# Decoder layer with attention, mLSTM heads and a 64-expert routed mixture

A Trainium2 kernel in raw Bass, and a series of changes to it. Each change is traced through the code, then its result is given.

The kernel runs two 128-token streams through attention, mLSTM heads, a shared expert and 64 routed experts, with one instruction queue per engine and hand-placed semaphores. Most weights stream through ring, which the expert phase divides into four slots; the sync queue reloads a slot once e_filled and y_filled show that the matmuls have read it. Experts go in pairs: the tensor engine gathers tokens through bank[7] and bank[4], computes gate and up products in bank[6] and bank[7], writes down products to bank[4] and bank[5], and accumulates outputs in bank[0] to bank[3]. The scalar and vector engines evacuate those banks, and counts such as x_copied, y_hi, y_lo and c_used order the reuse. Each round takes up to 64 tokens per expert, and further rounds run when cnt is larger.

## The inputs

The reference program's inputs, by name, type and shape:

~~~text
x_prompt: float32 [1, 128, 1024]
x_sample: float32 [1, 128, 1024]
cache_attn_k: float32 [1, 1, 2, 128, 64]
cache_attn_v: float32 [1, 1, 2, 128, 64]
state_mlstm_c: float32 [1, 1, 2, 4, 128, 128]
state_mlstm_n: float32 [1, 1, 2, 4, 128]
state_mlstm_m: float32 [1, 1, 2, 4]
c: float32 [1, 1024]
c_ctx: float32 [1024]
w_mod: float32 [1, 1024, 6144]
b_mod: float32 [1, 6144]
norm1_w: float32 [1, 1024]
norm2_w: float32 [1, 1024]
w_in: float32 [1, 1024, 2832]
q_norm_w: float32 [1, 64]
k_norm_w: float32 [1, 64]
b_gates: float32 [1, 2, 2, 4]
m_norm_w: float32 [1, 512]
w_out: float32 [1, 1024, 1024]
router_w: float32 [1, 1024, 64]
router_bias: float32 [1, 64]
w_gate: float32 [1, 64, 1024, 256]
w_up: float32 [1, 64, 1024, 256]
w_down: float32 [1, 64, 256, 1024]
ws_gate: float32 [1, 1024, 256]
ws_up: float32 [1, 1024, 256]
ws_down: float32 [1, 256, 1024]
~~~

## The kernel

This version passes the check below. Parts that the changes do not touch are left out, as marked.

~~~python
from contextlib import ExitStack
import numpy as np
import concourse.bass as bass
from concourse import mybir
F32 = mybir.dt.float32
F32R = mybir.dt.float32r
I32 = mybir.dt.int32
ALU = mybir.AluOpType
ACT = mybir.ActivationFunctionType
AX = mybir.AxisListType
P = 128
NST = 2
D = 1024
KD = D // P
NH, NKV, DH = 8, 2, 64
GQ = NH // NKV
NM, DM = 4, 128
NE, TOPK, NG, TOPG = 64, 8, 8, 4
GE = NE // NG
FE = 256
JF = FE // P
GRID_W = 64
EPS = 1e-6
NEG = -1e30
ROUTED_SCALE = 2.5
THETA = 10000.0
QA, KA, VA, GT, QM, KM, VM, OM = 0, 512, 640, 768, 784, 1296, 1808, 2320
PIN = 2832
CHUNKS = [(0, 512), (512, 272), (784, 512), (1296, 512), (1808, 512), (2320, 512)]
HEADS = [[0, 2, 4, 6, 1, 3, 5, 7], [0, 2, 1, 3, 4, 6, 5, 7]]
ROWS = 40
CAP = 64
ROUNDS = NST * P // CAP
EW = KD * FE
SLOT = 3 * EW
NSLOT = 4
CH = 4096
def build(nc, t, o, overflow_at=CAP):
    ctx = ExitStack()
    with ctx:
        early = ExitStack()
        late = ExitStack()
        def sb(name, shape, dt=F32, where=ctx):
            return where.enter_context(nc.sbuf_tensor(name, shape, dt))
        def sem(name):
            return ctx.enter_context(nc.semaphore(name))
        def bc(ap, axis, shape):
            return ap.unsqueeze(axis).to_broadcast(shape)
        bank = [ctx.enter_context(nc.psum_tensor(f"bank{b}", [P, 512], F32)) for b in range(8)]
# ... lines 50 to 77 left out
        def claim(name):
            if before[name]:
                nc.tensor.wait_ge(drained[where[name]], before[name])
            return bank[where[name]]
        def complete(name, ins):
            ins.then_inc(filled[where[name]], 1)
        def product(eng, name):
            eng.wait_ge(filled[where[name]], fills[name])
            return bank[where[name]]
        def drain(name, ins):
            ins.then_inc(drained[where[name]], 1)
        def evacuated(eng, name):
            eng.wait_ge(drained[where[name]], drains[name])
# ... lines 91 to 205 left out
        state_out = sem("state_out")
        h_ms, h_sd, o_sig, hm_ready = sem("h_ms"), sem("h_sd"), sem("o_sig"), sem("hm_ready")
        gb_ready, gb_used = sem("gb_ready"), sem("gb_used")
        x1_ready = sem("x1_ready")
        score_ready, chosen_ready, posm_ready, cnt_ready = (
# ... lines 211 to 213 left out
        out_done = sem("out_done")
        gu_loaded = [sem(f"gu_loaded{s}") for s in range(NSLOT)]
        dn_loaded = [sem(f"dn_loaded{s}") for s in range(NSLOT)]
        one_ready, one_used = sem("one_ready"), sem("one_used")
        x_filled = [sem(f"xe_filled{i}") for i in range(2)]
        x_copied = [sem(f"xe_copied{i}") for i in range(2)]
        t_filled, t_copied = sem("t_filled"), sem("t_copied")
        e_filled, e_silu, e_act = sem("e_filled"), sem("e_silu"), sem("e_act")
        y_filled, y_hi, y_lo = sem("y_filled"), sem("y_hi"), sem("y_lo")
        c_used, all_done, final_ready = sem("c_used"), sem("all_done"), sem("final_ready")
        seen = {"dve": 0, "act": 0, "pool": 0}
        def then_wait(eng, key, s, ins):
            seen[key] += 1
            ins.then_inc(s, 1)
            eng.wait_ge(s, seen[key])
        def chunk(c, *dims):
            return ring[:, (c % 4) * CH:(c % 4 + 1) * CH]
# ... lines 231 to 243 left out
        N_LOADS = len(loads)
# ... lines 245 to 250 left out
        def expert_tiles(s):
            base = s * SLOT
            return (ring[:, base:base + EW].rearrange("p (k f) -> p k f", k=KD),
                    ring[:, base + EW:base + 2 * EW].rearrange("p (k f) -> p k f", k=KD),
                    ring[:, base + 2 * EW:base + 3 * EW].rearrange("p (j n) -> p j n", j=JF))
# ... lines 256 to 260 left out
        def _(sp):
            def chunk_free(i):
                if isinstance(last_use[i], str):
                    product(sp, last_use[i])
                else:
                    sp.wait_ge(chunk_used, last_use[i])
            def load_chunk(i):
                if i >= 4:
                    chunk_free(i - 4)
                for src, off, w in loads[i]:
                    kk, n = src.shape[1], src.shape[2]
                    dst = chunk(i)[:, 0:kk * w].rearrange("p (k n) -> p k n", k=kk)[:, :, off:off + n]
                    sp.dma_start(dst, src).then_inc(chunk_loaded[i % 4], 16)
            for i in range(10):
                load_chunk(i)
            sp.dma_start(wout, t["w_out"][0].rearrange("(k p) n -> p k n", p=P)).then_inc(wout_loaded, 16)
            for i in range(10, N_LOADS):
                load_chunk(i)
            def load_gate_up(s, e):
                sp.dma_start(ring[:, s * SLOT:s * SLOT + EW], gate_dram[e]).then_inc(gu_loaded[s], 16)
                sp.dma_start(ring[:, s * SLOT + EW:s * SLOT + 2 * EW], up_dram[e]).then_inc(gu_loaded[s], 16)
            def load_down(s, e):
                sp.dma_start(ring[:, s * SLOT + 2 * EW:(s + 1) * SLOT], down_dram[e]).then_inc(dn_loaded[s], 16)
            for i in range(N_LOADS - 4, N_LOADS):
                chunk_free(i)
            for s in range(2):
                load_gate_up(s, s)
                load_down(s, s)
            product(sp, "y1_1")
            sp.wait_ge(state_out, 16 * 6)
            sp.wait_ge(drained[where["y1_1"]], drains["y1_1"])
            sp.wait_ge(x1_ready, 4)
            sp.dma_start(ws[:, 0:EW], t["ws_gate"][0].rearrange("(p k) f -> p (k f)", k=KD)).then_inc(ws_loaded, 16)
            sp.dma_start(ws[:, EW:2 * EW], t["ws_up"][0].rearrange("(p k) f -> p (k f)", k=KD)).then_inc(ws_loaded, 16)
            sp.dma_start(ws[:, 2 * EW:3 * EW], t["ws_down"][0].rearrange("(p j) n -> p (j n)", j=JF)).then_inc(ws_loaded, 16)
            for s in range(2, NSLOT):
                load_gate_up(s, s)
                load_down(s, s)
            def refill(e0, done):
                for s in range(0, NSLOT, 2):
                    for j in range(2):
                        sp.wait_ge(e_filled, done + (s + j + 1))
                        load_gate_up(s + j, e0 + (s + j))
                    sp.wait_ge(y_filled, done + (s + 2))
                    for j in range(2):
                        load_down(s + j, e0 + (s + j))
            with sp.Fori(0, NE // NSLOT - 1) as g:
                refill(g * NSLOT + NSLOT, g * NSLOT)
            sp.wait_ge(cnt_ready, 1)
            cnt = sp.value_load(cint[0:1, 0:1], min_val=0, max_val=NST * P)
            for r in range(1, ROUNDS):
                with sp.If(cnt > r * overflow_at):
                    with sp.Fori(0, NE // NSLOT) as g:
                        refill(g * NSLOT, g * NSLOT + (r * NE - NSLOT))
            sp.wait_ge(final_ready, 4)
            sp.dma_start(o["y_prompt"][0], outb[:, 0, :]).then_inc(out_done, 16)
            sp.dma_start(o["y_sample"][0], outb[:, 1, :]).then_inc(out_done, 16)
            sp.wait_ge(out_done, 32)
        @block.gpsimd
        def _(pool):
            def chain(ins):
                then_wait(pool, "pool", pool_done, ins)
            chain(pool.memset(ident[:, :], 0.0))
            pool.affine_select(out=ident[:, :], in_=ident[:, :], compare_op=ALU.not_equal, fill=1.0, base=0,
                               pattern=[[-1, P]], channel_multiplier=1).then_inc(consts, 1)
            pool.memset(grow[:, :, :], 0.0).then_inc(grow_zero, 1)
            pool.memset(ones[:, :], 1.0).then_inc(consts, 1)
            pool.dma_start(wqk[:, 0, :], t["q_norm_w"][0].partition_broadcast(P)).then_inc(qk_loaded, 16)
            pool.dma_start(wqk[:, 1, :], t["k_norm_w"][0].partition_broadcast(P)).then_inc(qk_loaded, 16)
            pool.dma_start(rope[:, :, :], t["rope"]).then_inc(qk_loaded, 16)
            for j in range(2):
                pool.dma_start(kdup[:, 1, :, j, :], t["cache_attn_k"][0, 0].rearrange("h t d -> t h d")).then_inc(qk_loaded, 16)
            pool.dma_start(vcache[:, :, :], t["cache_attn_v"][0, 0].rearrange("h t d -> t h d")).then_inc(qk_loaded, 16)
            pool.dma_start(bg[:, :, :, :].rearrange("p a b c -> p (a b c)"),
                           t["b_gates"][0].rearrange("a b c -> (a b c)").partition_broadcast(P)).then_inc(ml_loaded, 16)
            chain(pool.memset(m0[:, :], NEG))
            for d in range(2):
                pool.dma_start(m0[32 * d + NM:32 * d + 2 * NM, :],
# ... lines 339 to 360 left out
            pool.iota(iota[:, :], [[1, CAP]], base=0, channel_multiplier=0,
                      allow_small_or_imprecise_dtypes=True).then_inc(late_consts, 1)
            pool.wait_ge(kout_ready, 1)
            pool.dma_start(o["new_attn_k"][0, 0].rearrange("h t d -> t h d"),
                           proj[:, 0, KA:VA].rearrange("p (h d) -> p h d", h=NKV)).then_inc(state_out, 16)
            pool.dma_start(o["new_attn_v"][0, 0].rearrange("h t d -> t h d"),
                           proj[:, 0, VA:GT].rearrange("p (h d) -> p h d", h=NKV)).then_inc(state_out, 16)
            pool.wait_ge(rows_in, 1)
            for d in range(2):
                pool.dma_start(o["new_mlstm_m"][0, 0, d].rearrange("(h a) -> h a", a=1),
                               mlast[32 * d:32 * d + NM, 1:2]).then_inc(state_out, 16)
            for n in range(2):
                evacuated(pool, f"g1_{n}")
            product(pool, "pv1")
            pool.wait_ge(late_consts, 2)
            pool.wait_ge(const_masks, 4)
            for s in range(NST):
                pool.partition_broadcast(gb[:, s, :], grow[32 * s:32 * s + 1, 0, :]).then_inc(gb_ready, 1)
                pool.wait_ge(gb_ready, s + 1)
            for n in range(2):
                evacuated(pool, f"c{n}")
            pool.dma_start(o["new_mlstm_c"][0, 0].rearrange("a h d e -> d (a h) e"), cst[:, :, :]).then_inc(state_out, 16)
            evacuated(pool, "nT")
            pool.dma_start(o["new_mlstm_n"][0, 0].rearrange("a h d -> (a h) d"), nst[:, :]).then_inc(state_out, 16)
            pool.wait_ge(x1_ready, 4)
            for n in range(2):
                evacuated(pool, f"g2_{n}")
            for s in range(NST):
                pool.partition_broadcast(gb[:, s, :], grow[32 * s:32 * s + 1, 1, :]).then_inc(gb_ready, 1)
                pool.wait_ge(gb_ready, 3 + s)
            pool.wait_ge(state_out, 16 * 6)
            pool.dma_start(rw[:, :, :], t["router_w"][0].rearrange("(p k) e -> p k e", k=KD)).then_inc(rt_loaded, 16)
            pool.dma_start(rb[:, :], t["router_bias"][0].partition_broadcast(P)).then_inc(rt_loaded, 16)
            chain(pool.memset(tri[:, :, :], 1.0))
            pool.affine_select(out=tri[:, :, :], in_=tri[:, :, :], compare_op=ALU.is_gt, fill=0.0, base=0,
                               pattern=[[1, NG], [-1, NG]], channel_multiplier=0).then_inc(late_consts, 1)
            pool.memset(posm[:, :, :], -1.0).then_inc(late_consts, 1)
            pool.memset(gate[:, :, :], 0.0).then_inc(late_consts, 1)
        @block.tensor
        def _(pe):
            mm = nc.tensor.matmul
            def chunk_ready(i):
                pe.wait_ge(chunk_loaded[i % 4], need[i])
            def mod_columns(name, first):
                ps = claim(name)
                for i in range(4):
                    chunk_ready(first + i)
                    q, a = i // 2, i % 2
                    w = chunk(first + i).rearrange("p (k n) -> p k n", k=4)
                    for k in range(KD):
                        for kk in range(4):
                            ins = mm(ps[:, (q * KD + k) * 2:(q * KD + k) * 2 + 2], w[:, kk, k::KD],
                                     csil[:, 4 * a + kk, 0::32], start=(i == 0 and k == 0 and kk == 0),
                                     stop=(a == 1 and kk == 3), skip_group_check=True)
                    if i < 3:
                        ins.then_inc(chunk_used, 1)
                    else:
                        ins.then_inc(filled[where[name]], 1)
            def mod_rows(name, first):
                ps = [claim(f"{name}_{n}") for n in range(2)]
                for a in range(2):
                    chunk_ready(first + a)
                    w = chunk(first + a).rearrange("p (k n) -> p k n", k=4)
                    for n in range(2):
                        for kk in range(4):
                            ins = mm(ps[n][0:33, :], csil[:, 4 * a + kk, :], w[:, kk, 512 * n:512 * n + 512],
                                     start=(a == 0 and kk == 0), stop=(a == 1 and kk == 3))
                        if a == 1:
# ... lines 429 to 431 left out
            def transpose_tokens(prefix, ready, count):
                pe.wait_ge(ready, count)
                for b in range(4):
                    ps = claim(f"{prefix}{b}")
                    for k in range(4):
                        ins = nc.tensor.transpose(ps[:, k * P:k * P + P], xnv[:, b % 2, 4 * (b // 2) + k, :], ident[:, :])
                    complete(f"{prefix}{b}", ins)
            def project(c):
                lo, w = CHUNKS[c]
                chunk_ready(4 + c)
                wv = chunk(4 + c)[:, 0:KD * w].rearrange("p (k n) -> p k n", k=KD)
                for s in range(NST):
                    ps = claim(f"pj{c}_{s}")
                    for k in range(KD):
                        ins = mm(ps[:, 0:w], hT[:, k, s * P:s * P + P], wv[:, k, :], start=(k == 0), stop=(k == KD - 1))
                    complete(f"pj{c}_{s}", ins)
            def qk_transposes(s):
# ... lines 449 to 461 left out
            def scores(s):
# ... lines 463 to 466 left out
                for i, h in enumerate(HEADS[s]):
# ... lines 468 to 470 left out
                    r = (h % 2) * DH
                    ins = mm(ps[:, (i % per) * nk:(i % per + 1) * nk], qT[r:r + DH, h // 2, :],
                             kT[r:r + DH, h // GQ, 0:s + 1, :].rearrange("p a k -> p (a k)"), start=True, stop=True)
                    if i % per == per - 1:
                        complete(name, ins)
# ... lines 476 to 485 left out
            def attend(s):
# ... lines 487 to 489 left out
                for g in range(NKV):
                    for par in range(2):
                        for kb in range(s + 1):
                            v = proj[:, s, VA + g * DH:VA + g * DH + DH] if kb == 0 else vcache[:, g, :]
                            i = HEADS[s].index(g * GQ + par)
                            ins = mm(ps[par * DH:par * DH + DH, g * 256:g * 256 + 256], v,
                                     ptT[:, kb, i:i + 2, :], start=(kb == 0), stop=(kb == s))
                complete(f"pv{s}", ins)
            def m_transposes(s):
                for name, off in (("qm", QM), ("km", KM)):
                    evacuated(pe, f"pj{2 if name == 'qm' else 3}_{s}")
                    ps = claim(f"{name}{s}")
                    for h in range(NM):
                        ins = nc.tensor.transpose(ps[:, h * P:h * P + P], proj[:, s, off + h * DM:off + h * DM + DM], ident[:, :])
                    complete(f"{name}{s}", ins)
            def m_scores(s):
                evacuated(pe, f"qm{s}")
                evacuated(pe, f"km{s}")
                ps = claim(f"st{s}")
                for h in range(NM):
                    ins = mm(ps[:, h * P:h * P + P], kmT[:, h, :], qmT[:, h, :], start=True, stop=True)
                complete(f"st{s}", ins)
            def m_max_rows(s):
                if s == 0:
                    pe.wait_ge(const_masks, 4)
                for d in range(2):
                    ps = claim(f"bm{s}_{d}")
                    for h in range(NM):
                        ins = mm(ps[:, h * P:h * P + P], sel[:, 8 * d + 4 * s + h, :], rows[:, 4, :], start=True, stop=True)
                    complete(f"bm{s}_{d}", ins)
# ... lines 520 to 537 left out
            def m_state():
                for d in range(2):
                    ps = claim(f"c{d}")
                    for h in range(NM):
                        ins = mm(ps[:, h * DM:h * DM + DM], kw[:, d, h, :], proj[:, 0, VM + h * DM:VM + h * DM + DM],
                                 start=True, stop=True)
                    complete(f"c{d}", ins)
            def m_initial():
                for d in range(2):
                    ps = claim(f"in_{d}")
                    for h in range(NM):
                        ins = mm(ps[:, h * DM:h * DM + DM], qmT[:, h, :], c0[:, d * NM + h, :], start=True, stop=True)
                    complete(f"in_{d}", ins)
            def m_out_transposes(s):
                pe.wait_ge(hm_ready, s + 1)
                ps = claim(f"hm{s}")
                for h in range(NM):
                    ins = nc.tensor.transpose(ps[:, h * P:h * P + P], hs[:, s, h * DM:h * DM + DM], ident[:, :])
                complete(f"hm{s}", ins)
# ... lines 557 to 624 left out
            for s in range(NST):
                for k in range(KD):
                    ins = mm(ps[:, s * NE:(s + 1) * NE], hT[:, k, s * P:s * P + P], rw[:, k, :],
                             start=(k == 0), stop=(k == KD - 1))
            complete("rt", ins)
# ... lines 630 to 636 left out
            for name, off in (("sg", 0), ("su", EW)):
                ps = claim(name)
                w = ws[:, off:off + EW].rearrange("p (k f) -> p k f", k=KD)
                for j in range(JF):
                    for k in range(KD):
                        ins = mm(ps[:, j * 256:(j + 1) * 256], w[:, k, j::JF], hT[:, k, :], start=(k == 0), stop=(k == KD - 1))
                complete(name, ins)
            pe.wait_ge(chosen_ready, 1)
            ps = claim("pos")
            mm(ps[:, 0:NE], before_tok[:, :], chosen[:, 0, :], start=True, stop=True)
            mm(ps[:, NE:2 * NE], ones[:, :], chosen[:, 0, :], start=True, stop=False)
            mm(ps[:, NE:2 * NE], before_tok[:, :], chosen[:, 1, :], start=False, stop=True)
            mm(ps[:, 2 * NE:3 * NE], ones[:, :], chosen[:, 0, :], start=True, stop=False)
            ins = mm(ps[:, 2 * NE:3 * NE], ones[:, :], chosen[:, 1, :], start=False, stop=True)
            complete("pos", ins)
            acc = [[bank[0], bank[1]], [bank[2], bank[3]]]
            pe.wait_ge(sact_ready, 1)
            evacuated(pe, "rt")
# ... lines 655 to 658 left out
            for s in range(NST):
                for n in range(2):
                    for j in range(JF):
                        mm(acc[s][n][:, :], sact[:, j, s * P:s * P + P], wd[:, j, 512 * n:512 * n + 512],
                           start=(j == 0), stop=False, skip_group_check=True)
            def gather(half, pair_no):
                if half == 0:
                    pe.wait_ge(one_ready, pair_no + 1)
                    pe.wait_ge(posm_ready, 1)
                ps = bank[7] if half == 0 else bank[4]
                for k in range(4):
                    kk = 4 * half + k
                    for i, (s, h) in enumerate(((0, hhi), (0, hlo), (1, hhi), (1, hlo))):
                        ins = mm(ps[:, k * P:k * P + P], h[:, s, kk, :], pone[:, s, :, :].rearrange("p a b -> p (a b)"), start=(i == 0), stop=(i == 3))
                ins.then_inc(x_filled[half], 1)
            def slots_to_tokens(e, pair_no):
                pe.wait_ge(one_ready, pair_no + 1)
                for s in range(NST):
                    nc.tensor.transpose(bank[6][:, s * P:s * P + P],
                                        pone_f(s), ident[:, :])
                for s in range(NST):
                    ins = mm(bank[6][:, 256:258], pone_f(s), gate[:, s, bass.ds(e, 2)], start=(s == 0), stop=(s == 1))
                ins.then_inc(t_filled, 1)
            def pone_f(s):
                return pone[:, s, :, :].rearrange("p a b -> p (a b)").bitcast(F32)
            def pair(par, e, n_pair, n_gather, n_load):
                for j in range(2):
                    slot = 2 * par + j
                    wg, wu, _ = expert_tiles(slot)
                    pe.wait_ge(gu_loaded[slot], n_load * 32 + 32)
                    if j == 0:
                        pe.wait_ge(x_copied[0], n_gather + 1)
                        pe.wait_ge(x_copied[1], n_gather + 1)
                        pe.wait_ge(t_copied, n_gather + 1)
                    for g, w in enumerate((wg, wu)):
                        for f in range(JF):
                            off = (g * JF + f) * CAP
                            for k in range(KD):
                                ins = mm(bank[6 + j][:, off:off + CAP], w[:, k, f::JF], xe[:, k, j * CAP:(j + 1) * CAP],
                                         start=(k == 0), stop=(k == KD - 1))
                    ins.then_inc(e_filled, 1)
                for n in range(2):
                    for j in range(2):
                        slot = 2 * par + j
                        wdn = expert_tiles(slot)[2]
                        if n == 0:
                            pe.wait_ge(dn_loaded[slot], n_load * 16 + 16)
                            pe.wait_ge(e_act, n_pair * 2 + (j + 1))
                        for f in range(JF):
                            ins = mm(bank[4 + n][j * CAP:(j + 1) * CAP, :], act_e[:, j, f, :],
                                     wdn[:, f, 512 * n:512 * n + 512], start=(f == 0), stop=(f == JF - 1))
                    ins.then_inc(y_filled, 1)
                slots_to_tokens(e + 2, n_gather + 1)
                gather(0, n_gather + 1)
                for n in range(2):
                    pe.wait_ge(y_hi, n_pair * 2 + (n + 1))
                    pe.wait_ge(y_lo, n_pair * 2 + (n + 1))
                    for s in range(NST):
                        for y in (yhi, ylo):
                            ins = mm(acc[s][n][:, :], ptone[:, par, s * P:s * P + P], y[:, n, :],
                                     start=False, stop=False, skip_group_check=True)
                    if n == 0:
                        gather(1, n_gather + 1)
                ins.then_inc(c_used, 1)
            def all_pairs(r):
                if r == 0:
                    pe.wait_ge(hhi_ready, 1)
                    evacuated(pe, "hb1_1")
                    evacuated(pe, "sg")
                    evacuated(pe, "su")
                    evacuated(pe, "pos")
                else:
                    pe.wait_ge(t_copied, r * (NE // 2 + 1))
                    pe.wait_ge(x_copied[0], r * (NE // 2 + 1))
                    pe.wait_ge(x_copied[1], r * (NE // 2 + 1))
                slots_to_tokens(0, r * (NE // 2 + 1))
                gather(0, r * (NE // 2 + 1))
                gather(1, r * (NE // 2 + 1))
                with pe.Fori(0, NE // 4) as it:
                    for par in range(2):
                        done = it * 2 + par
                        pair(par, it * 4 + 2 * par, done + r * (NE // 2), done + r * (NE // 2 + 1), it + r * (NE // 4))
                pe.wait_ge(c_used, (r + 1) * (NE // 2))
            all_pairs(0)
            pe.wait_ge(cnt_ready, 1)
            cnt = pe.value_load(cint[0:1, 0:1], min_val=0, max_val=NST * P)
            for r in range(1, ROUNDS):
                with pe.If(cnt > r * overflow_at):
                    all_pairs(r)
            pe.sem_inc(all_done, 1)
        @block.scalar
        def _(act):
            A = nc.scalar.activation
            act.dma_start(ccol[:, 0, :], t["c_ctx"].rearrange("(p k) -> p k", k=KD)).then_inc(c_loaded, 16)
            act.dma_start(ccol[:, 1, :], t["c"][0].rearrange("(p k) -> p k", k=KD)).then_inc(c_loaded, 16)
            act.dma_start(xt[:, 0, :], t["x_prompt"][0]).then_inc(x_loaded, 16)
            act.dma_start(xt[:, 1, :], t["x_sample"][0]).then_inc(x_loaded, 16)
            act.dma_start(bcol[:, :, :], t["b_mod"][0].rearrange("(j p k) -> p j k", j=6, k=KD)).then_inc(col_loaded, 16)
            act.dma_start(ncol[:, 0, :], t["norm1_w"][0].rearrange("(p k) -> p k", k=KD)).then_inc(col_loaded, 16)
            act.dma_start(ncol[:, 1, :], t["norm2_w"][0].rearrange("(p k) -> p k", k=KD)).then_inc(col_loaded, 16)
            act.wait_ge(c_loaded, 32)
            A(cexp[:, :, :], ccol[:, :, :], ACT.Exp, scale=-1.0).then_inc(c_exp, 1)
            def token_norm(i):
                for s in range(NST):
                    if i == 1:
                        act.wait_ge(x1_ready, 2 * (s + 1))
                    A(xnv[:, s, :, :], xt[:, s, :], ACT.Square, accum_out=ss[:, i, s:s + 1]).then_inc(sq_ready, 1)
                act.wait_ge(ms_ready, i + 1)
                A(rstd[:, i, :], ss[:, i, :], ACT.Sqrt).then_inc(sd_ready, 1)
            def layer_input(prefix, a, b):
                for n in (1, 3):
                    ps = product(act, f"{prefix}{n}")
                    for i in range(4):
                        k = 4 * (n // 2) + i
                        ins = A(hT[:, k, P:2 * P], ps[:, i * P:i * P + P], ACT.Identity,
                                bias=b[:, 0, k, 1:2], scale=a[:, k, 1:2])
                    drain(f"{prefix}{n}", ins)
            def copy_out(name, dst, cols_=slice(0, 512), src_shape=None, **kw_):
                ps = product(act, name)
                src = ps[:, cols_]
                if src_shape:
                    src = src.rearrange(*src_shape[0], **src_shape[1])
                drain(name, A(dst, src, ACT.Copy, **kw_))
# ... lines 782 to 785 left out
            def proj_out(c):
                lo, w = CHUNKS[c]
                copy_out(f"pj{c}_1", proj[:, 1, lo:lo + w], slice(0, w))
            def softmax_exp(s):
                nk = (s + 1) * P
                per = 512 // nk
                for h in range(NH):
# ... lines 793 to 795 left out
                    if s == 1 and h == 0:
                        for b in range(2):
                            evacuated_pt0()
                    ins = A(pw[:, h * nk:(h + 1) * nk], bank[where[name]][:, (h % per) * nk:(h % per + 1) * nk], ACT.Exp,
                            bias=mx[:, s, h:h + 1], scale=DH ** -0.5, accum_out=rs[:, s, h:h + 1])
                    if h % per == per - 1:
                        drain(name, ins)
                act.wait_ge(drained[where[f"s{s}_{NH // per - 1}"]], drains[f"s{s}_{NH // per - 1}"])
                act.sem_inc(p_exp, 1)
            def evacuated_pt0():
                act.wait_ge(filled[where["pt0_1"]], fills["pt0_1"])
            proj_out(0)
            proj_out(1)
            act.wait_ge(qk_ms, 1)
            A(rsq[:, :], ssq[:, :], ACT.Sqrt).then_inc(qk_sd, 1)
            proj_out(2)
            act.wait_ge(qk_ms, 2)
            A(rsq[:, :], ssq[:, :], ACT.Sqrt).then_inc(qk_sd, 1)
            act.wait_ge(lf_abs, 1)
            A(rows[:, 1, :], rows[:, 1, :], ACT.Exp, scale=-1.0).then_inc(lf_exp, 1)
# ... lines 816 to 835 left out
            def decay_exp(s):
                for d in range(2):
                    act.wait_ge(dlog_ready, 2 * s + d + 1)
                    A(dec[:, d, :, :], dec[:, d, :, :], ACT.Exp).then_inc(dexp_ready, 1)
            decay_exp(0)
            act.wait_ge(filled[where["pv0"]], fills["pv0"])
            for b in (0, 1):
                copy_out(f"pt1_{b}", ptT[:, 0, 4 * b:4 * b + 4, :].rearrange("p a b -> p (a b)"))
            copy_out("pv1", hT[:, 0:4, P:2 * P], slice(0, 512), (("p (a b) -> p a b",), dict(a=4)))
            copy_out("qm1", qmT[:, :, :].rearrange("p a b -> p (a b)"))
            act.wait_ge(d_ready, 2)
            copy_out("st1", stS[:, :, :].rearrange("p a b -> p (a b)"))
            def head_root(s):
                act.wait_ge(h_ms, s + 1)
                A(hss[:, 1, :], hss[:, 0, :], ACT.Sqrt).then_inc(h_sd, 1)
            for s in range(NST):
                evacuated(act, f"pj5_{s}")
                A(og[:, s, :], og[:, s, :], ACT.Sigmoid).then_inc(o_sig, 1)
            head_root(0)
            for d in range(2):
                copy_out(f"c{d}", cst[:, NM * d:NM * d + NM, :].rearrange("p a b -> p (a b)"))
            decay_exp(1)
            for d in range(2):
                ps = product(act, f"in_{d}")
                for h in range(NM):
                    ins = A(kw[:, d, h, :], ps[:, h * DM:h * DM + DM], ACT.Copy,
                            scale=cols[:, 3, 32 * d + NM + h:32 * d + NM + h + 1])
                drain(f"in_{d}", ins)
            head_root(1)
            for s in range(NST):
                ps = product(act, f"hm{s}")
                drain(f"hm{s}", A(hT[:, 4:8, s * P:s * P + P], ps[:, :].rearrange("p (a b) -> p a b", a=4), ACT.Copy))
            token_norm(1)
            layer_input("x2T", acol2, modc2)
            ps = product(act, "rt")
            A(sc[:, :, :].rearrange("p s e -> p (s e)"), ps[:, 0:2 * NE], ACT.Sigmoid).then_inc(score_ready, 1)
            act.wait_ge(score_ready, 1)
            act.sem_inc(drained[where["rt"]], 1)
            for s in range(NST):
                for a in range(2):
                    ps = product(act, f"hb{s}_{a}")
                    drain(f"hb{s}_{a}", A(hhi[:, s, 4 * a:4 * a + 4, :], ps[:, :].rearrange("p (a b) -> p a b", a=4), ACT.Copy))
            ps = product(act, "sg")
            drain("sg", A(ssil[:, :, :], ps[:, :].rearrange("p (a b) -> p a b", a=JF), ACT.Silu))
            def pair(par, n_pair, n_gather):
                for j in range(2):
                    act.wait_ge(e_filled, n_pair * 2 + (j + 1))
                    A(sil[:, j, :], bank[6 + j][:, 0:JF * CAP], ACT.Silu).then_inc(e_silu, 1)
                for n in range(2):
                    act.wait_ge(y_filled, n_pair * 2 + (n + 1))
                    A(yhi[:, n, :], bank[4 + n][:, :], ACT.Copy, scale=gslot[:, par:par + 1]).then_inc(y_hi, 1)
                act.wait_ge(x_filled[0], n_gather + 2)
                A(xe[:, 0:4, :], bank[7][:, :].rearrange("p (a b) -> p a b", a=4), ACT.Copy).then_inc(x_copied[0], 1)
            def all_pairs(r):
                n_g = r * (NE // 2 + 1)
                act.wait_ge(x_filled[0], n_g + 1)
                A(xe[:, 0:4, :], bank[7][:, :].rearrange("p (a b) -> p a b", a=4), ACT.Copy).then_inc(x_copied[0], 1)
                with act.Fori(0, NE // 4) as it:
                    for par in range(2):
                        done = it * 2 + par
                        pair(par, done + r * (NE // 2), done + n_g)
            evacuated(act, "pos")
            all_pairs(0)
            act.wait_ge(cnt_ready, 1)
            cnt = act.value_load(cint[0:1, 0:1], min_val=0, max_val=NST * P)
            for r in range(1, ROUNDS):
                with act.If(cnt > r * overflow_at):
                    all_pairs(r)
        @block.vector
        def _(dve):
            V = nc.vector
            def chain(ins):
                then_wait(dve, "dve", dve_done, ins)
            chain(V.memset(csil[:, :, :], 0.0))
            dve.wait_ge(c_exp, 1)
# ... lines 911 to 914 left out
            def token_norm(i):
                dve.wait_ge(sq_ready, 2 * (i + 1))
                V.tensor_scalar(ss[:, i, :], ss[:, i, :], 1.0 / D, EPS, ALU.mult, ALU.add).then_inc(ms_ready, 1)
                dve.wait_ge(sd_ready, i + 1)
                chain(V.reciprocal(rstd[:, i, :], rstd[:, i, :]))
                for s in range(NST):
                    V.tensor_scalar(xnv[:, s, :, :], xt[:, s, :].rearrange("t (p k) -> t k p", k=KD),
                                    rstd[:, i, s:s + 1], None, ALU.mult).then_inc(xn_ready, 1)
# ... lines 923 to 943 left out
            def proj_out(c):
                lo, w = CHUNKS[c]
                ps = product(dve, f"pj{c}_0")
                drain(f"pj{c}_0", V.tensor_copy(proj[:, 0, lo:lo + w], ps[:, 0:w]))
            def qk_norm(s):
# ... lines 949 to 962 left out
                if s == 0:
                    V.sem_inc(kout_ready, 1)
                else:
                    sw = sq[:, :].rearrange("p (h a j f) -> p (h a) j f", a=2, j=2, f=16)
# ... lines 967 to 979 left out
            def gate_rows():
                ps = product(dve, "gatesT")
                V.tensor_copy(rows[:, 0, :], ps[0:ROWS, 0:P])
                drain("gatesT", V.tensor_copy(rows[:, 2, :], ps[0:ROWS, P:2 * P]))
                evacuated(dve, "gatesT")
                V.scalar_tensor_tensor(out=rows[:, 1, :], in0=rows[:, 2, :], scalar=-1.0, in1=rows[:, 2, :],
                                       op0=ALU.mult, op1=ALU.max).then_inc(lf_abs, 1)
# ... lines 987 to 1013 left out
            def softmax_norm(s):
                nk = (s + 1) * P
                dve.wait_ge(p_exp, s + 1)
                chain(V.reciprocal(rr[:, s, :], rs[:, s, :]))
                pv = pw[:, 0:NH * nk].rearrange("p (h k) -> p h k", k=nk)
                V.tensor_tensor(pv, pv, bc(rr[:, s, :], 2, [P, NH, nk]), ALU.mult).then_inc(p_ready, 1)
            def copy_out(name, dst, **kw_):
                ps = product(dve, name)
                drain(name, V.tensor_copy(dst, ps[:, :]))
# ... lines 1023 to 1036 left out
            def decay_scores(s):
                evacuated(dve, f"st{s}")
                for d in range(2):
                    dve.wait_ge(dexp_ready, 2 * s + d + 1)
                    V.tensor_tensor(dec[:, d, :, :], dec[:, d, :, :], stS[:, :, :], ALU.mult).then_inc(d_ready, 1)
            def heads_out(s):
# ... lines 1043 to 1079 left out
                chain(V.tensor_reduce(hss[:, 0, :], tmp, AX.X, ALU.add))
                V.tensor_scalar(hss[:, 0, :], hss[:, 0, :], 1.0 / DM, EPS, ALU.mult, ALU.add).then_inc(h_ms, 1)
                dve.wait_ge(h_sd, s + 1)
                chain(V.reciprocal(hss[:, 1, :], hss[:, 1, :]))
                chain(V.tensor_tensor(out, out, bc(hss[:, 1, :], 2, [P, NM, DM]), ALU.mult))
                chain(V.tensor_tensor(hs[:, s, :], hs[:, s, :], mw[:, :], ALU.mult))
                V.tensor_tensor(hs[:, s, :], hs[:, s, :], og[:, s, :], ALU.mult).then_inc(hm_ready, 1)
            def add_row(name, g):
                for n in range(2):
                    ps = product(dve, f"{name}_{n}")
                    ins = V.tensor_tensor(grow[0:33, g, 512 * n:512 * n + 512], ps[0:33, :],
                                          grow[0:33, g, 512 * n:512 * n + 512], ALU.add)
                    drain(f"{name}_{n}", ins)
# ... lines 1093 to 1168 left out
            dve.wait_ge(cm_loaded, 48)
            dve.wait_ge(o_sig, 1)
            heads_out(0)
            decay_logs(1)
# ... lines 1173 to 1175 left out
            drain("nT", V.tensor_copy(nst[:, :], ps[0:NH, 0:P]))
            dve.wait_ge(o_sig, 2)
            heads_out(1)
            dve.wait_ge(gb_ready, 2)
            for s in range(NST):
                for n in range(2):
# ... lines 1182 to 1241 left out
            def one_hots(e):
                pv = posm[:, bass.ds(e, 2), :]
                V.tensor_tensor(pone[:, :, :, :].rearrange("p s e c -> p e s c"), bc(iota[:, :], 1, [P, 4, CAP]).rearrange("p (a b) c -> p a b c", a=2),
                                bc(pv, 3, [P, 2, NST, CAP]), ALU.is_equal).then_inc(one_ready, 1)
# ... lines 1246 to 1251 left out
            def turned(par):
                V.tensor_copy(ptone[:, par, :], bank[6][:, 0:256])
                V.tensor_copy(gslot[0:CAP, par:par + 1], bank[6][0:CAP, 256:257])
                V.tensor_copy(gslot[CAP:P, par:par + 1], bank[6][CAP:P, 257:258]).then_inc(t_copied, 1)
            def gathered(n):
                dve.wait_ge(x_filled[1], n)
                V.tensor_copy(xe[:, 4:8, :], bank[4][:, :].rearrange("p (a b) -> p a b", a=4)).then_inc(x_copied[1], 1)
            def pair(par, e, n_pair, n_gather):
                dve.wait_ge(x_filled[1], n_gather + 1)
                one_hots(e + 2)
                for j in range(2):
                    dve.wait_ge(e_silu, n_pair * 2 + (j + 1))
                    V.tensor_tensor(act_e[:, j, :, :].rearrange("p a b -> p (a b)"),
                                    bank[6 + j][:, JF * CAP:2 * JF * CAP],
                                    sil[:, j, :], ALU.mult).then_inc(e_act, 1)
                for n in range(2):
                    dve.wait_ge(y_hi, n_pair * 2 + (n + 1))
                    V.scalar_tensor_tensor(out=ylo[:, n, :], in0=bank[4 + n][:, :], scalar=gslot[:, par:par + 1],
                                           in1=yhi[:, n, :].bitcast(F32), op0=ALU.mult, op1=ALU.subtract).then_inc(y_lo, 1)
                dve.wait_ge(t_filled, n_gather + 2)
                turned(1 - par)
                gathered(n_gather + 2)
            def all_pairs(r):
                n_g = r * (NE // 2 + 1)
                if r:
                    dve.wait_ge(one_ready, n_g)
                    chain_free = V.tensor_scalar(posm[:, :, :], posm[:, :, :], -float(CAP), None, ALU.add)
                    chain_free.then_inc(posm_ready, 1)
                    dve.wait_ge(posm_ready, r + 1)
                    dve.wait_ge(x_filled[1], n_g)
                    one_hots(0)
                dve.wait_ge(t_filled, n_g + 1)
                if r:
                    dve.wait_ge(c_used, r * (NE // 2))
                turned(0)
                gathered(n_g + 1)
                with dve.Fori(0, NE // 4) as it:
                    for par in range(2):
                        done = it * 2 + par
                        pair(par, it * 4 + 2 * par, done + r * (NE // 2), done + n_g)
            all_pairs(0)
            cnt = dve.value_load(cint[0:1, 0:1], min_val=0, max_val=NST * P)
            for r in range(1, ROUNDS):
                with dve.If(cnt > r * overflow_at):
                    all_pairs(r)
            dve.wait_ge(all_done, 1)
            dve.wait_ge(gb_ready, 4)
            for s in range(NST):
                for n in range(2):
# ... lines 1301 to 1303 left out
_OUTS = [("y_prompt", (1, P, D)), ("y_sample", (1, P, D)), ("new_attn_k", (1, 1, NKV, P, DH)),
# ... lines 1305 to 1316 left out
def kernel(**inputs):
# ... lines 1318 to 1323 left out
    for name, value in inputs.items():
        a = np.ascontiguousarray(value)
        arrays[f"in_{name}"] = a
        t[name] = nc.dram_tensor(f"in_{name}", a.shape, mybir.dt.from_np(a.dtype), kind="ExternalInput").ap()
    for name, shape in _OUTS:
        o[name] = nc.dram_tensor(f"out_{name}", shape, F32, kind="ExternalOutput").ap()
# ... lines 1330 to 1333 left out
~~~

## The check

Each version is built for the chip and then run in the instruction-level simulator with its race detector on. The run must end, and the outputs must be finite and agree with the reference within bounds. A version can fail by a data race (a PSUM bank conflict among them), a semaphore race, a deadlock, NaN or inf, wrong values, a read of memory that it has not written, or a refusal by the build. The simulator fills memory that was never written with NaN and refuses most reads of bytes that still belong to an earlier tile.

## Change 1, to the kernel above

~~~diff
--- before.py
+++ after.py
@@ -296,22 +296,22 @@
             for s in range(2, NSLOT):
                 load_gate_up(s, s)
                 load_down(s, s)
-            def refill(e0, done):
+            def refill(g, done):
                 for s in range(0, NSLOT, 2):
                     for j in range(2):
                         sp.wait_ge(e_filled, done + (s + j + 1))
-                        load_gate_up(s + j, e0 + (s + j))
+                        load_gate_up(s + j, g * NSLOT + (s + j))
                     sp.wait_ge(y_filled, done + (s + 2))
                     for j in range(2):
-                        load_down(s + j, e0 + (s + j))
-            with sp.Fori(0, NE // NSLOT - 1) as g:
-                refill(g * NSLOT + NSLOT, g * NSLOT)
+                        load_down(s + j, g * NSLOT + (s + j))
+            with sp.Fori(1, NE // NSLOT) as g:
+                refill(g, (g - 1) * NSLOT)
             sp.wait_ge(cnt_ready, 1)
             cnt = sp.value_load(cint[0:1, 0:1], min_val=0, max_val=NST * P)
             for r in range(1, ROUNDS):
                 with sp.If(cnt > r * overflow_at):
                     with sp.Fori(0, NE // NSLOT) as g:
-                        refill(g * NSLOT, g * NSLOT + (r * NE - NSLOT))
+                        refill(g, g * NSLOT + (r * NE - NSLOT))
             sp.wait_ge(final_ready, 4)
             sp.dma_start(o["y_prompt"][0], outb[:, 0, :]).then_inc(out_done, 16)
             sp.dma_start(o["y_sample"][0], outb[:, 1, :]).then_inc(out_done, 16)
@@ -728,9 +728,7 @@
                     evacuated(pe, "su")
                     evacuated(pe, "pos")
                 else:
-                    pe.wait_ge(t_copied, r * (NE // 2 + 1))
-                    pe.wait_ge(x_copied[0], r * (NE // 2 + 1))
-                    pe.wait_ge(x_copied[1], r * (NE // 2 + 1))
+                    pe.wait_ge(y_hi, r * NE)
                 slots_to_tokens(0, r * (NE // 2 + 1))
                 gather(0, r * (NE // 2 + 1))
                 gather(1, r * (NE // 2 + 1))
@@ -738,14 +736,14 @@
                     for par in range(2):
                         done = it * 2 + par
                         pair(par, it * 4 + 2 * par, done + r * (NE // 2), done + r * (NE // 2 + 1), it + r * (NE // 4))
-                pe.wait_ge(c_used, (r + 1) * (NE // 2))
             all_pairs(0)
             pe.wait_ge(cnt_ready, 1)
             cnt = pe.value_load(cint[0:1, 0:1], min_val=0, max_val=NST * P)
             for r in range(1, ROUNDS):
                 with pe.If(cnt > r * overflow_at):
                     all_pairs(r)
-            pe.sem_inc(all_done, 1)
+            ins = mm(bank[7][0:1, 0:1], ones[:, 0:1], ones[:, 0:1], start=True, stop=True)
+            ins.then_inc(all_done, 1)
         @block.scalar
         def _(act):
             A = nc.scalar.activation
@@ -883,6 +881,8 @@
                     A(sil[:, j, :], bank[6 + j][:, 0:JF * CAP], ACT.Silu).then_inc(e_silu, 1)
                 for n in range(2):
                     act.wait_ge(y_filled, n_pair * 2 + (n + 1))
+                    if n == 0:
+                        act.wait_ge(c_used, n_pair)
                     A(yhi[:, n, :], bank[4 + n][:, :], ACT.Copy, scale=gslot[:, par:par + 1]).then_inc(y_hi, 1)
                 act.wait_ge(x_filled[0], n_gather + 2)
                 A(xe[:, 0:4, :], bank[7][:, :].rearrange("p (a b) -> p a b", a=4), ACT.Copy).then_inc(x_copied[0], 1)
~~~

The change indexes refill by group, makes overflow rounds on the tensor queue start on y_hi, removes that queue's closing c_used wait, signals all_done from a matmul into bank[7], and adds a c_used wait before yhi is written. Two things are to be checked: whether every scalar-engine read of bank[7] is ordered before later matmuls write it, and whether the new c_used wait can always be met.

On the scalar queue, `pair` raises `y_hi` twice, then waits on `x_filled[0]`, copies bank[7] into xe and raises `x_copied[0]`. With the prologue copy, round 0 makes 33 copies. The tensor queue's last pair waits for `x_copied[0]` at 32, and for `y_hi` at 64 before its last combine matmuls. The 33rd copy is issued behind the 64th `y_hi`, so neither count covers it. After `cnt_ready` comes `ins = mm(bank[7][0:1, 0:1], ones[:, 0:1], ones[:, 0:1], start=True, stop=True)`.

That matmul writes partition 0 while the copy may be reading partitions 0-127. The Trainium skill's page on PSUM calls two engines in one bank and quadrant an unarbitrated collision, disjoint bytes included. An entered overflow round has the same gap at `gather(0, ...)`; the closing matmul meets it even when none is entered.

`act.wait_ge(c_used, n_pair)` asks for the previous pair's combine, which stands on the tensor queue ahead of the matmul raising `y_filled` to 2 * n_pair + 1, awaited just before. It can always be met; the closing write to bank[7] is unordered.

Verdict: it fails with a data race.

Result: the version failed with a data race.

~~~text
PsumBankConflict: PSUM bank conflict (core 0): PE WRITE(bank7) and the earlier Activation READ(bank7) both use PSUM bank 7, partitions 0-31, and nothing orders them: the earlier instruction is Activation instruction #259 and engine PE is only synchronized with Activation instructions through #258. Two engines may not access one 2048-byte PSUM bank within the same 32-partition quadrant at the same time, reads included and whether or not their bytes overlap (here partitions 0-127 on Activation and 0-0 on PE): the bank is one single-ported RAM per partition and the hardware does not arbitrate. On trn2 the NEFF runs to completion and NRT reports TRAINIUM_NC_ERROR_TYPE_PSUM_COLLISION (NRT_EXEC_COMPLETED_WITH_ERR, code 1004), a colliding read can return corrupted data and a colliding Activation or DVE write is mostly dropped; measured for every pairing of a PE write, an Activation read or write and a DVE read or write in one block, clean across quadrants and across banks. Order the two with a semaphore wait, or put them on different banks. (neuron-cc's scheduler fences such pairs, in a pass concourse does not run; Tile serializes the accesses to each PSUM bank.)
[cut]
~~~

## Change 2, to the kernel above

~~~diff
--- before.py
+++ after.py
@@ -296,22 +296,22 @@
             for s in range(2, NSLOT):
                 load_gate_up(s, s)
                 load_down(s, s)
-            def refill(e0, done):
+            def refill(g, done):
                 for s in range(0, NSLOT, 2):
                     for j in range(2):
                         sp.wait_ge(e_filled, done + (s + j + 1))
-                        load_gate_up(s + j, e0 + (s + j))
+                        load_gate_up(s + j, g * NSLOT + (s + j))
                     sp.wait_ge(y_filled, done + (s + 2))
                     for j in range(2):
-                        load_down(s + j, e0 + (s + j))
-            with sp.Fori(0, NE // NSLOT - 1) as g:
-                refill(g * NSLOT + NSLOT, g * NSLOT)
+                        load_down(s + j, g * NSLOT + (s + j))
+            with sp.Fori(1, NE // NSLOT) as g:
+                refill(g, (g - 1) * NSLOT)
             sp.wait_ge(cnt_ready, 1)
             cnt = sp.value_load(cint[0:1, 0:1], min_val=0, max_val=NST * P)
             for r in range(1, ROUNDS):
                 with sp.If(cnt > r * overflow_at):
                     with sp.Fori(0, NE // NSLOT) as g:
-                        refill(g * NSLOT, g * NSLOT + (r * NE - NSLOT))
+                        refill(g, g * NSLOT + (r * NE - NSLOT))
             sp.wait_ge(final_ready, 4)
             sp.dma_start(o["y_prompt"][0], outb[:, 0, :]).then_inc(out_done, 16)
             sp.dma_start(o["y_sample"][0], outb[:, 1, :]).then_inc(out_done, 16)
@@ -728,9 +728,7 @@
                     evacuated(pe, "su")
                     evacuated(pe, "pos")
                 else:
-                    pe.wait_ge(t_copied, r * (NE // 2 + 1))
-                    pe.wait_ge(x_copied[0], r * (NE // 2 + 1))
-                    pe.wait_ge(x_copied[1], r * (NE // 2 + 1))
+                    pe.wait_ge(y_hi, r * NE)
                 slots_to_tokens(0, r * (NE // 2 + 1))
                 gather(0, r * (NE // 2 + 1))
                 gather(1, r * (NE // 2 + 1))
@@ -745,7 +743,8 @@
             for r in range(1, ROUNDS):
                 with pe.If(cnt > r * overflow_at):
                     all_pairs(r)
-            pe.sem_inc(all_done, 1)
+            ins = mm(bank[7][0:1, 0:1], ones[:, 0:1], ones[:, 0:1], start=True, stop=True)
+            ins.then_inc(all_done, 1)
         @block.scalar
         def _(act):
             A = nc.scalar.activation
@@ -861,7 +860,11 @@
                     ins = A(kw[:, d, h, :], ps[:, h * DM:h * DM + DM], ACT.Copy,
                             scale=cols[:, 3, 32 * d + NM + h:32 * d + NM + h + 1])
                 drain(f"in_{d}", ins)
-            head_root(1)
+            for s in range(NST):
+                evacuated(act, f"pj5_{s}")
+                A(og[:, s, :], og[:, s, :], ACT.Sigmoid).then_inc(o_sig, 1)
+                act.wait_ge(h_ms, s + 1)
+                A(hss[:, 1, :], hss[:, 0, :], ACT.Sqrt).then_inc(h_sd, 1)
             for s in range(NST):
                 ps = product(act, f"hm{s}")
                 drain(f"hm{s}", A(hT[:, 4:8, s * P:s * P + P], ps[:, :].rearrange("p (a b) -> p a b", a=4), ACT.Copy))
@@ -883,6 +886,8 @@
                     A(sil[:, j, :], bank[6 + j][:, 0:JF * CAP], ACT.Silu).then_inc(e_silu, 1)
                 for n in range(2):
                     act.wait_ge(y_filled, n_pair * 2 + (n + 1))
+                    if n == 0:
+                        act.wait_ge(c_used, n_pair)
                     A(yhi[:, n, :], bank[4 + n][:, :], ACT.Copy, scale=gslot[:, par:par + 1]).then_inc(y_hi, 1)
                 act.wait_ge(x_filled[0], n_gather + 2)
                 A(xe[:, 0:4, :], bank[7][:, :].rearrange("p (a b) -> p a b", a=4), ACT.Copy).then_inc(x_copied[0], 1)
~~~

The change indexes refill by group, replaces three waits with one on y_hi, adds one on c_used, signals all_done from a matmul, and puts a sigmoid-and-root loop in place of head_root(1). Two things are to be checked: whether og and hss hold the intended values when o_sig and h_sd release heads_out, and whether the scalar engine's last copy from bank[7] is ordered before the closing matmul.

The scalar queue already applies Sigmoid to both og slices and runs `head_root(0)`, leaving `o_sig` at 2 and `h_sd` at 1. The new loop's s = 0 trip repeats Sigmoid on og[:, 0, :], then waits for `h_ms` at 1, a count `heads_out(0)` raised long before, and reads hss[:, 0, :] with Sqrt. On the vector queue, `heads_out(1)` follows `dve.wait_ge(o_sig, 2)`, met by the original sigmoids, and the earlier wait for `h_sd` at 1, met by `head_root(0)`. Its `chain(V.tensor_reduce(hss[:, 0, :], tmp, AX.X, ALU.add))` overwrites hss before it reaches the wait for `h_sd` at 2. The extra Sqrt's read and this write are therefore unordered.

Later in the same pass, the extra root supplies `h_sd` 2 before the real second root, which raises 3, and og[:, 1, :] gets a second Sigmoid. The reduction comes ahead of both uses.

At the closing matmul, `c_used` counts only tensor work, so the 33rd scalar copy from bank[7] is uncovered too. That lies after the expert loop; the hss race is met first.

Verdict: it fails with a data race.

Result: the version failed with a data race.

~~~text
RaceCondition: Single-core race (core 0)
WRITE(hss) without proper synchronization with prior op READ(hss) which is Activation instruction #80, but this WRITE is only synchronized with Activation instructions through #78.
Prior Instruction I-2957 : ACT Activation wait:S[h_ms]>=1 out=[dt.float32@hss_set+4:[[8, 128], [1, 4]]] in=[dt.float32@hss_set:[[8, 128], [1, 4]], 0, 1, 0] func=ActivationFunctionType.Sqrt  update:S[h_sd]++1
Current Instruction I-3535 : DVE TensorReduce wait:S[dve_done]>=54 out=[dt.float32@hss_set:[[8, 128], [1, 4]]] in=[dt.float32@sq_set:[[640, 128], [128, 4], [1, 128]]] op=AluOpType.add axis=AxisListType.X  update:S[dve_done]++1
~~~

## Change 3, to the kernel above

~~~diff
--- before.py
+++ after.py
@@ -296,22 +296,22 @@
             for s in range(2, NSLOT):
                 load_gate_up(s, s)
                 load_down(s, s)
-            def refill(e0, done):
+            def refill(g, done):
                 for s in range(0, NSLOT, 2):
                     for j in range(2):
                         sp.wait_ge(e_filled, done + (s + j + 1))
-                        load_gate_up(s + j, e0 + (s + j))
+                        load_gate_up(s + j, g * NSLOT + (s + j))
                     sp.wait_ge(y_filled, done + (s + 2))
                     for j in range(2):
-                        load_down(s + j, e0 + (s + j))
-            with sp.Fori(0, NE // NSLOT - 1) as g:
-                refill(g * NSLOT + NSLOT, g * NSLOT)
+                        load_down(s + j, g * NSLOT + (s + j))
+            with sp.Fori(1, NE // NSLOT) as g:
+                refill(g, (g - 1) * NSLOT)
             sp.wait_ge(cnt_ready, 1)
             cnt = sp.value_load(cint[0:1, 0:1], min_val=0, max_val=NST * P)
             for r in range(1, ROUNDS):
                 with sp.If(cnt > r * overflow_at):
                     with sp.Fori(0, NE // NSLOT) as g:
-                        refill(g * NSLOT, g * NSLOT + (r * NE - NSLOT))
+                        refill(g, g * NSLOT + (r * NE - NSLOT))
             sp.wait_ge(final_ready, 4)
             sp.dma_start(o["y_prompt"][0], outb[:, 0, :]).then_inc(out_done, 16)
             sp.dma_start(o["y_sample"][0], outb[:, 1, :]).then_inc(out_done, 16)
@@ -387,7 +387,6 @@
                 evacuated(pool, f"g2_{n}")
             for s in range(NST):
                 pool.partition_broadcast(gb[:, s, :], grow[32 * s:32 * s + 1, 1, :]).then_inc(gb_ready, 1)
-                pool.wait_ge(gb_ready, 3 + s)
             pool.wait_ge(state_out, 16 * 6)
             pool.dma_start(rw[:, :, :], t["router_w"][0].rearrange("(p k) e -> p k e", k=KD)).then_inc(rt_loaded, 16)
             pool.dma_start(rb[:, :], t["router_bias"][0].partition_broadcast(P)).then_inc(rt_loaded, 16)
@@ -728,9 +727,7 @@
                     evacuated(pe, "su")
                     evacuated(pe, "pos")
                 else:
-                    pe.wait_ge(t_copied, r * (NE // 2 + 1))
-                    pe.wait_ge(x_copied[0], r * (NE // 2 + 1))
-                    pe.wait_ge(x_copied[1], r * (NE // 2 + 1))
+                    pe.wait_ge(y_hi, r * NE)
                 slots_to_tokens(0, r * (NE // 2 + 1))
                 gather(0, r * (NE // 2 + 1))
                 gather(1, r * (NE // 2 + 1))
@@ -738,14 +735,14 @@
                     for par in range(2):
                         done = it * 2 + par
                         pair(par, it * 4 + 2 * par, done + r * (NE // 2), done + r * (NE // 2 + 1), it + r * (NE // 4))
-                pe.wait_ge(c_used, (r + 1) * (NE // 2))
             all_pairs(0)
             pe.wait_ge(cnt_ready, 1)
             cnt = pe.value_load(cint[0:1, 0:1], min_val=0, max_val=NST * P)
             for r in range(1, ROUNDS):
                 with pe.If(cnt > r * overflow_at):
                     all_pairs(r)
-            pe.sem_inc(all_done, 1)
+            ins = mm(bank[7][0:1, 0:1], ones[:, 0:1], ones[:, 0:1], start=True, stop=True)
+            ins.then_inc(all_done, 1)
         @block.scalar
         def _(act):
             A = nc.scalar.activation
@@ -861,7 +858,11 @@
                     ins = A(kw[:, d, h, :], ps[:, h * DM:h * DM + DM], ACT.Copy,
                             scale=cols[:, 3, 32 * d + NM + h:32 * d + NM + h + 1])
                 drain(f"in_{d}", ins)
-            head_root(1)
+            for s in range(NST):
+                evacuated(act, f"pj5_{s}")
+                A(og[:, s, :], og[:, s, :], ACT.Sigmoid).then_inc(o_sig, 1)
+                act.wait_ge(h_ms, s + 1)
+                A(hss[:, 1, :], hss[:, 0, :], ACT.Sqrt).then_inc(h_sd, 1)
             for s in range(NST):
                 ps = product(act, f"hm{s}")
                 drain(f"hm{s}", A(hT[:, 4:8, s * P:s * P + P], ps[:, :].rearrange("p (a b) -> p a b", a=4), ACT.Copy))
@@ -883,6 +884,8 @@
                     A(sil[:, j, :], bank[6 + j][:, 0:JF * CAP], ACT.Silu).then_inc(e_silu, 1)
                 for n in range(2):
                     act.wait_ge(y_filled, n_pair * 2 + (n + 1))
+                    if n == 0:
+                        act.wait_ge(c_used, n_pair)
                     A(yhi[:, n, :], bank[4 + n][:, :], ACT.Copy, scale=gslot[:, par:par + 1]).then_inc(y_hi, 1)
                 act.wait_ge(x_filled[0], n_gather + 2)
                 A(xe[:, 0:4, :], bank[7][:, :].rearrange("p (a b) -> p a b", a=4), ACT.Copy).then_inc(x_copied[0], 1)
~~~

The change reworks refill indexing and the expert-loop waits, signals all_done from a matmul, drops a gb_ready wait, and replaces head_root(1) with a sigmoid-and-root loop. Two things are to be checked: whether the closing matmul's write to bank[7] is ordered after every read of it, and whether each og slice gets one sigmoid and each h_sd count matches its own hss root.

In round 0 the scalar engine copies bank[7] 33 times, the last behind its 64th `y_hi`. The tensor queue waits for `x_copied[0]` at 32 and `y_hi` at 64, then reaches the closing matmul into bank[7]. That last read is uncovered, but the place lies after the whole expert loop.

Before that loop, `head_root(0)` has raised `h_sd` to 1 and both og slices have had their Sigmoid. The replacement loop starts again at s = 0: a second Sigmoid on og[:, 0, :], then `act.wait_ge(h_ms, s + 1)`, already met at 1, and a Sqrt reading hss[:, 0, :]. The vector queue enters `heads_out(1)` on `o_sig` at 2, which the original sigmoids supplied, and its `tensor_reduce` writes hss[:, 0, :] ahead of `dve.wait_ge(h_sd, s + 1)`. The only earlier root it waited for is `head_root(0)`'s.

So the vector write can meet the extra Sqrt's read with nothing between them. The loop raises `h_sd` to 2 from s = 0 and to 3 from s = 1, so the later reciprocal is also released by the wrong root. The hss write precedes it and is met first.

Verdict: it fails with a data race.

Result: the version failed with a data race.

~~~text
RaceCondition: Single-core race (core 0)
WRITE(hss) without proper synchronization with prior op READ(hss) which is Activation instruction #80, but this WRITE is only synchronized with Activation instructions through #78.
Prior Instruction I-2951 : ACT Activation wait:S[h_ms]>=1 out=[dt.float32@hss_set+4:[[8, 128], [1, 4]]] in=[dt.float32@hss_set:[[8, 128], [1, 4]], 0, 1, 0] func=ActivationFunctionType.Sqrt  update:S[h_sd]++1
Current Instruction I-3529 : DVE TensorReduce wait:S[dve_done]>=54 out=[dt.float32@hss_set:[[8, 128], [1, 4]]] in=[dt.float32@sq_set:[[640, 128], [128, 4], [1, 128]]] op=AluOpType.add axis=AxisListType.X  update:S[dve_done]++1
~~~

## Change 4, to the kernel above

This one passes the check and is taken as given; a later change starts from it.

~~~diff
--- before.py
+++ after.py
@@ -728,9 +728,7 @@
                     evacuated(pe, "su")
                     evacuated(pe, "pos")
                 else:
-                    pe.wait_ge(t_copied, r * (NE // 2 + 1))
-                    pe.wait_ge(x_copied[0], r * (NE // 2 + 1))
-                    pe.wait_ge(x_copied[1], r * (NE // 2 + 1))
+                    pe.wait_ge(y_hi, r * NE)
                 slots_to_tokens(0, r * (NE // 2 + 1))
                 gather(0, r * (NE // 2 + 1))
                 gather(1, r * (NE // 2 + 1))
~~~

## Change 5, on top of change 4

~~~diff
--- before.py
+++ after.py
@@ -300,18 +300,18 @@
                 for s in range(0, NSLOT, 2):
                     for j in range(2):
                         sp.wait_ge(e_filled, done + (s + j + 1))
-                        load_gate_up(s + j, e0 + (s + j))
+                        load_gate_up(s + j, g * NSLOT + (s + j))
                     sp.wait_ge(y_filled, done + (s + 2))
                     for j in range(2):
-                        load_down(s + j, e0 + (s + j))
-            with sp.Fori(0, NE // NSLOT - 1) as g:
-                refill(g * NSLOT + NSLOT, g * NSLOT)
+                        load_down(s + j, g * NSLOT + (s + j))
+            with sp.Fori(1, NE // NSLOT) as g:
+                refill(g, (g - 1) * NSLOT)
             sp.wait_ge(cnt_ready, 1)
             cnt = sp.value_load(cint[0:1, 0:1], min_val=0, max_val=NST * P)
             for r in range(1, ROUNDS):
                 with sp.If(cnt > r * overflow_at):
                     with sp.Fori(0, NE // NSLOT) as g:
-                        refill(g * NSLOT, g * NSLOT + (r * NE - NSLOT))
+                        refill(g, g * NSLOT + (r * NE - NSLOT))
             sp.wait_ge(final_ready, 4)
             sp.dma_start(o["y_prompt"][0], outb[:, 0, :]).then_inc(out_done, 16)
             sp.dma_start(o["y_sample"][0], outb[:, 1, :]).then_inc(out_done, 16)
@@ -881,6 +881,8 @@
                     A(sil[:, j, :], bank[6 + j][:, 0:JF * CAP], ACT.Silu).then_inc(e_silu, 1)
                 for n in range(2):
                     act.wait_ge(y_filled, n_pair * 2 + (n + 1))
+                    if n == 0:
+                        act.wait_ge(c_used, n_pair)
                     A(yhi[:, n, :], bank[4 + n][:, :], ACT.Copy, scale=gslot[:, par:par + 1]).then_inc(y_hi, 1)
                 act.wait_ge(x_filled[0], n_gather + 2)
                 A(xe[:, 0:4, :], bank[7][:, :].rearrange("p (a b) -> p a b", a=4), ACT.Copy).then_inc(x_copied[0], 1)
~~~

The change makes refill's body compute expert numbers from g while its parameter stays e0, passes group indices at both call sites, and adds a c_used wait before the first yhi write of each pair. Two things are to be checked: whether g inside refill denotes the current loop index at both calls, and whether c_used can reach n_pair without waiting on that same pair's y_hi.

`refill` is nested in the sync queue's function, and both `as g` clauses bind g in that same function. Python looks a free name up at the call, and each call stands inside its loop, so g is the current index; the argument arriving as e0 is not read. `sp.Fori(1, NE // NSLOT)` gives g = 1 to 15, hence experts 4 to 63 with done = 0 to 56. For slot s + j the wait is `e_filled` at 4(g - 1) + s + j + 1, raised after that slot's previous gate and up matmuls. Overflow rounds load expert 4g + s + j with done = 4g + 64r - 4, again one group behind.

The combine of pair n_pair - 1 raises `c_used` to n_pair. It waits for `y_hi` and `y_lo` at 2 * n_pair, counts that earlier pairs raise. On the tensor queue it also precedes the matmul raising `y_filled` to 2 * n_pair + 1, which the scalar queue awaits first. The Trainium skill's TensorE page has matmuls complete in program order, so the new wait is already met there; pair 0 waits for zero.

Verdict: it passes the check.

Result: the version passed the check.

## Change 6, on top of change 5

~~~diff
--- before.py
+++ after.py
@@ -296,7 +296,7 @@
             for s in range(2, NSLOT):
                 load_gate_up(s, s)
                 load_down(s, s)
-            def refill(e0, done):
+            def refill(g, done):
                 for s in range(0, NSLOT, 2):
                     for j in range(2):
                         sp.wait_ge(e_filled, done + (s + j + 1))
@@ -387,7 +387,6 @@
                 evacuated(pool, f"g2_{n}")
             for s in range(NST):
                 pool.partition_broadcast(gb[:, s, :], grow[32 * s:32 * s + 1, 1, :]).then_inc(gb_ready, 1)
-                pool.wait_ge(gb_ready, 3 + s)
             pool.wait_ge(state_out, 16 * 6)
             pool.dma_start(rw[:, :, :], t["router_w"][0].rearrange("(p k) e -> p k e", k=KD)).then_inc(rt_loaded, 16)
             pool.dma_start(rb[:, :], t["router_bias"][0].partition_broadcast(P)).then_inc(rt_loaded, 16)
~~~

The change renames refill's first parameter from e0 to g and removes the wait on gb_ready after each of the second pair of partition_broadcast instructions. Two things are to be checked: whether gb_ready reaching 4 still means that both slices of gb are complete for the vector engine, and whether refill's expert numbers and done thresholds follow the loop index at both call sites.

After its first two broadcasts the Pool queue waits for `gb_ready` at 1 and then 2, so those have finished. The second pair writes gb[:, 0, :] from grow row 0 and gb[:, 1, :] from grow row 32, and each raises `gb_ready` by one on completion. Neither reads what the other writes, so the Pool rule in the Trainium skill's GPSIMD page, that consecutive instructions do not order the Q7 cores, has nothing to break. The following memsets and `affine_select` name tri, posm and gate. Four increments exist in all, so `dve.wait_ge(gb_ready, 4)` passes only when both slices are written, in whichever order they finish.

In `refill`, the parameter g hides the outer g, and both calls pass that same loop index. The main loop gives experts 4g + s + j for g = 1 to 15 with done = 4(g - 1). An overflow round gives 4g + s + j for g = 0 to 15 with done = 4g + 64r - 4. Each `e_filled` threshold, done + s + j + 1, is the count raised after the slot's previous expert. Loads and thresholds are those of the version it starts from.

Verdict: it passes the check.

Result: the version passed the check.
